# A change to a kernel

A Trainium2 kernel in raw Bass. Each change is traced through the code before it is run; then its result is given, and at the end why.

## The inputs

From the reference program:

~~~python
D_MODEL = 1024
BATCH = 1
SEQ = 256
DEPTH = 1
D_MIX = 512
N_BRANCH = 3
GLA_HEADS = 4
GLA_DK = 64
GLA_DV = 128
GLA_RANK = 16
GLA_TAU = 16.0
GLA_CHUNK = 64
POOL_WINDOWS = (2, 4, 8, 16)
POOL_GROUPS = 4
POOL_GC = D_MIX // POOL_GROUPS
MOBA_HEADS = 8
MOBA_DH = D_MIX // MOBA_HEADS
MOBA_BLOCK = 256
MOBA_TOPK = 3
MOBA_QBLOCK = 128
D_FF = -(-8 * D_MODEL // (3 * 256)) * 256
EPS = 1e-6
NEG = -1e30
IN_SIZES = (GLA_HEADS * GLA_DK, GLA_HEADS * GLA_DK, GLA_HEADS * GLA_DV, GLA_RANK,
            GLA_HEADS * GLA_DV, D_MIX, D_MIX, D_MIX, D_MIX, N_BRANCH * D_MODEL)
D_IN = sum(IN_SIZES)
D_FF_2 = 2816
HEAD_DIM = 64
NSA_HEADS = 8
NSA_KV_GROUPS = 2
NSA_HPG = NSA_HEADS // NSA_KV_GROUPS
CMP_BLOCK = 32
CMP_STRIDE = 16
CMP_HIDDEN = 256
SEL_BLOCK = 64
SEL_TOP_N = 16
SEL_Q_BLOCK = 64
WINDOW = 512
WIN_Q_BLOCK = 128
FOX_HEADS = 8
FOX_Q_BLOCK = 128
MEM_LEN = 256
MEM_HEADS = 4
MEM_HEAD_DIM = D_MODEL // MEM_HEADS
NUM_BUCKETS = 32
MAX_DISTANCE = 128
RMS_EPS = 1e-6
def setup_inputs(seed=0):
    out = dict(first_inputs(seed))
    for name, value in second_inputs(seed + 1).items():
        if name != "x":
            out[name + "_2"] = value
    return out
def setup_inputs(seed=0):
    import zlib
    import numpy as np
    out = dict(_drawn_inputs(seed))
    spreads = {}
    factors = {'gla_b_g': 2.933,
     'ffn1_norm_2': 8.0,
     'mix_norm_2': 8.0,
     'cmp_pos_k_2': 8.0,
     'cmp_pos_v_2': 3.42,
     'mem_q_norm_2': 8.0,
     'mem_kv_norm_2': 8.0,
     'ffn2_norm_2': 23.991,
     'final_norm_2': 8.378}
    for name, (base, spread) in spreads.items():
        noise = np.random.default_rng([zlib.crc32(name.encode()), seed]).standard_normal(out[name].shape)
        drawn = base * np.exp(spread * noise) if base else spread * noise
        out[name] = __import__('jax').numpy.asarray(drawn.astype(out[name].dtype))
    for name, factor in factors.items():
        out[name] = (out[name] * factor).astype(out[name].dtype)
    return out
~~~

## The kernel

This version passes the check below. Parts that the changes do not touch are left out, as marked.

~~~python
import itertools
from contextlib import ExitStack
import numpy as np
import concourse.bass as bass
from concourse import mybir
F32 = mybir.dt.float32
F32R = mybir.dt.float32r
U8 = mybir.dt.uint8
ALU = mybir.AluOpType
ACT = mybir.ActivationFunctionType
AX = mybir.AxisListType.X
NEG = -1e30
EPS = 1e-6
T = 256
D = 1024
FF = 2816
UNIT = 1024
# ... lines 18 to 72 left out
    units, chunks, at, held = [], {}, 0, []
    for name, weight, cols, rows in weight_chunks():
        n = len(cols) * (2 if isinstance(weight, tuple) else 1)
        kt = min(rows // 128, max(1, UNIT // n))
# ... lines 77 to 82 left out
        for name, k0, k, n in itertools.chain(*held):
# ... lines 84 to 89 left out
C_ID, C_CM, C_INV, C_ROW, C_RST = 0, 128, 512, 576, 577
# ... lines 91 to 130 left out
    def did(self, *key):
        self.n += 1
        if Signal.counting:
            self.value[key] = self.n
        assert self.value[key] == self.n, (self.sem.name, key)
        return self.sem, 1
    def at(self, *key):
        return self.sem, self.value.get(key, 0) if Signal.counting else self.value[key]
# ... lines 139 to 141 left out
    def at(self):
        return self.sem, 16 * self.times
# ... lines 144 to 146 left out
    def wait_ge(self, sem, value):
        if self.seen.get(sem.name, 0) < value:
            self.seen[sem.name] = value
            self.e.wait_ge(sem, value)
# ... lines 151 to 158 left out
        self.tiles, self.sem_full, self.sem_out, self.where = tiles, full, out, {}
# ... lines 160 to 162 left out
    def take(self, ring, *key):
        first, n = (0, 4) if ring == "big" else (4, 4)
        b = first + self.turn[ring] % n
        self.turn[ring] += 1
        self.uses[b] += 1
        self.where[key] = (b, self.uses[b])
        return self.tiles[b]
    def tile(self, *key):
        return self.tiles[self.where.get(key, (4, 1))[0]]
    def empty(self, *key):
        b, n = self.where[key]
        return self.sem_out[b], n - 1
# ... lines 175 to 177 left out
    def filled(self, *key):
        return self.sem_full[self.where[key][0]], 1
    def out(self, *key):
        b, n = self.where.get(key, (4, 0))
        return self.sem_out[b], n
    def emptied(self, *key):
        return self.sem_out[self.where.get(key, (4, 0))[0]], 1
class Split:
    def __init__(self, hi, lo, first, ready, second=None):
        self.hi, self.lo, self.first, self.ready, self.second = hi, lo, first, ready, second
    def of(self, f, n):
        hi, lo, first = self.second if self.second and f >= 4 else (self.hi, self.lo, self.first)
        return hi[:, first + f:first + f + n, :], lo[:, first + f:first + f + n, :]
# ... lines 191 to 194 left out
PRODUCTS = {"qk": ("b", "n0"), "g1": ("s", "n0"), "gv": ("a", "n0"), "gr": ("a", "n0"), "pu": ("b", "n0"),
# ... lines 196 to 221 left out
def order(chunks, n_units):
    left, split = {}, [0]
# ... lines 224 to 241 left out
        left[name] = STEPS[name]
# ... lines 243 to 371 left out
def build(nc, io):
    with ExitStack() as ctx:
        def sem(name):
            return ctx.enter_context(nc.semaphore(name))
        ctx.enter_context(nc.sbuf_tensor("slab", [128, ROOM // 4], F32))
# ... lines 377 to 400 left out
        row = fix.new("row", [128, D])
        sm = fix.new("sm", [128, 392])
        stat = fix.new("stat", [128, 64])
        junk = fix.new("junk", [128, 512])
        expo = fix.new("expo", [128, 8])
# ... lines 406 to 410 left out
        ident = cst[:, C_ID:C_ID + 128]
# ... lines 412 to 460 left out
        xe = ff.new("xe", [128, 2, D], off=arena)
        xrow = ff.new("xrow", [128, 2, 512], off=late)
        assert ff.off <= late
        m2 = Region("m2_", arena)
# ... lines 465 to 474 left out
        y2 = m2.new("y", [128, 2, D])
# ... lines 476 to 508 left out
        wide = nc.dram_tensor("wide", [128, 4096], F32).ap()
# ... lines 510 to 518 left out
        def small(stage, n, *key):
            if key not in small_at:
                small_at[key] = small_top[stage]
                small_top[stage] += n
                assert small_top[stage] <= (64 if stage == "all" else 392)
            return sm[:, small_at[key]:small_at[key] + n]
# ... lines 525 to 531 left out
        ps = Banks(banks, [sem(f"bank{i}_full") for i in range(8)], [sem(f"bank{i}_out") for i in range(8)])
# ... lines 533 to 538 left out
        w_hi, w_lo, used = signal("weights_upper"), signal("weights_lower"), signal("unit_multiplied")
        x_hi, x_lo, x_new = signal("features_upper"), signal("features_lower"), signal("x_updated")
        squared, sums, root_v, root = signal("squares"), signal("sums_of_squares"), signal("root_var"), signal("root")
        polish, diag_v, wide_r = signal("root_polish"), signal("root_diagonal"), signal("root_across")
        ones_set, expo_set, warm = signal("ones_set"), signal("exponent_set"), signal("first_table")
        gated = signal("gates_mixed")
# ... lines 545 to 554 left out
        end_v, end_a = signal("end_products"), signal("end_scaled")
        half_done = signal("last_product_first_tokens")
        land = {n: Landing(sem("l_" + n)) for n in (
            "raw0", "xT0", "xT1", "xT2", "xT3", "memT", "x0", "x1", "ident", "cst", "cols", "msk", "wg2", "wpl", "gnw", "row", "alibi", "row2", "pos0", "pos1", "hot",
            "tbl", "w2k0", "w2k1", "w2v", "mem", "decays", "dec", "scr", "wide", "rel0", "rel1", "row3", "ck_out",
            "cv_out", "ck", "cv")}
        land["kvx"] = Landing(sem("l_kvx"), 2)
        land.update({f"w1{i}": Landing(sem(f"l_w1{i}"), 4) for i in range(2)})
        units, chunks, _ = unit_plan()
        plan = list(order(chunks, len(units)))
        ends = {name: chunks[name][-1] for name in chunks}
# ... lines 566 to 593 left out
        norms = [Norm(i, f"n{i}", memx if i == 4 else x) for i in range(7)]
# ... lines 595 to 597 left out
        def x_at(i, n, t):
            return ps.out(f"{SUMMED[i]}{n}", t) if i in SUMMED else x_new.at(i, n, t)
# ... lines 600 to 630 left out
        FEATURES = {"moba": "yc", "fox": "ofox", "win": "onsa"}
# ... lines 632 to 659 left out
        def tensor(q):
            e = q.e
            ps.restart()
            def unit(name, j, u):
                kind, of = PRODUCTS[name]
                xs, ids = parts[of], chunks[name]
                _, kt, n, k0 = units[u]
                hi = slot(whi, u)[:, 0:kt * n].rearrange("p (k n) -> p k n", n=n)
                lo = slot(wlo, u)[:, 0:kt * n].rearrange("p (k n) -> p k n", n=n)
                n_out = {"a": 2, "b": n // 256, "s": 1}[kind]
                if j == 0:
                    for i in range(n_out):
                        ps.take("big", name, i)
                        q.wait_ge(*ps.empty(name, i))
                out = [ps.tile(name, i) for i in range(n_out)]
                first, last = j == 0, j == len(ids) - 1
                if u < NFIRST:
                    for k in range(kt):
                        q.wait_ge(*xs.ready(k0 + k))
                        q.wait_ge(*w_lo.at(u, k))
                        for f in range(n // 128):
                            o = out[f // 2][:, 256 * (f % 2):256 * (f % 2) + 256]
                            c = slice(128 * f, 128 * f + 128)
                            e.matmul(o, hi[:, k, c], xs.h(k0 + k), start=first and k == 0 and f % 2 == 0, stop=False,
                                     skip_group_check=True)
                            e.matmul(o, lo[:, k, c], xs.h(k0 + k), start=False, stop=False, skip_group_check=True)
                            r = e.matmul(o, hi[:, k, c], xs.l(k0 + k), start=False, stop=last and k == kt - 1,
                                         skip_group_check=True)
                    r.then_inc(*used.did(u))
                    return
                for k in range(kt):
                    q.wait_ge(*xs.ready(k0 + k))
                q.wait_ge(*w_lo.at(u, 0))
                if name == "f2dn1" and j >= len(ids) - 2:
                    last_units(j, len(ids) - 1, u, kt, n, k0, out, xs)
                elif kind == "a":
                    for k in range(kt):
                        for t in range(2):
                            o = out[t][:, 0:n]
                            xh = xs.h(k0 + k)[:, t * 128:t * 128 + 128]
# ... lines 700 to 706 stand in the diff
                        c = slice(128 * f, 128 * f + 128)
                        for k in range(kt):
                            e.matmul(o, hi[:, k, c], xs.h(k0 + k), start=first and k == 0 and f % 2 == 0, stop=False,
                                     skip_group_check=True)
                            e.matmul(o, lo[:, k, c], xs.h(k0 + k), start=False, stop=False, skip_group_check=True)
                            r = e.matmul(o, hi[:, k, c], xs.l(k0 + k), start=False, stop=last and k == kt - 1,
                                         skip_group_check=True)
                else:
                    o = out[0][0:n, 0:T]
                    for k in range(kt):
                        e.matmul(o, hi[:, k, :], xs.h(k), start=k == 0, stop=False)
                        e.matmul(o, lo[:, k, :], xs.h(k), start=False, stop=False)
                        r = e.matmul(o, hi[:, k, :], xs.l(k), start=False, stop=k == kt - 1)
# ... lines 720 to 741 stand in the diff
                    s = ps.take("small", "x", tag, (f0 + f) // 2)
                    q.wait_ge(*ps.empty("x", tag, (f0 + f) // 2))
                    for i in range(2):
                        for t in range(2):
# ... lines 746 to 751 stand in the diff
            def across(i):
                q.wait_ge(*ones_set.at())
                q.wait_ge(*diag_v.at(i))
                s = ps.take("small", "across", i)
                q.wait_ge(*ps.empty("across", i))
                for t in range(2):
                    r = e.matmul(s[:, 128 * t:128 * t + 128], ones[:, :], diag[:, t, :], start=True, stop=True)
                r.then_inc(*ps.filled("across", i))
# ... lines 760 to 763 left out
            def gla():
                s = ps.take("small", "gla_logits")
                q.wait_ge(*ps.empty("gla_logits"))
# ... lines 767 to 771 left out
                r.then_inc(*ps.filled("gla_logits"))
                for _ in range(6):
                    yield
                for pr in range(2):
                    for _ in range(4):
                        yield
                    for pair in range(4):
                        ss = [ps.take("small", "gla_level", 2 * pr + par, pair) for par in range(2)]
                        for par in range(2):
                            q.wait_ge(*ps.empty("gla_level", 2 * pr + par, pair))
                        q.wait_ge(*gla_v.at("scaled", pr, pair // 2))
                        for i in range(4):
                            lv, w = 2 * pair + i // 2, slice(128 * (i % 2), 128 * (i % 2) + 128)
                            for par in range(2):
                                pa = slice(64 * par, 64 * par + 64)
                                kk, qq = ((lKQ[pa, lv, w], lKQ[pa, lv, w]) if lv < 7
                                          else (gqk[pa, pr, w], gqk[pa, 2 + pr, w]))
                                r = e.matmul(ss[par][:, 128 * i:128 * i + 128], kk, qq, start=True, stop=True)
                                if i == 3:
                                    r.then_inc(*ps.filled("gla_level", 2 * pr + par, pair))
                        if pair < 3:
                            yield
                    for par in range(2):
                        pa, h = slice(64 * par, 64 * par + 64), 2 * pr + par
                        s = ps.take("small", "gla_cross", h)
                        q.wait_ge(*ps.empty("gla_cross", h))
                        e.matmul(s[:, 0:128], lKQ[pa, 7, 0:128], lKQ[pa, 7, 128:256], start=True,
                                 stop=True).then_inc(*ps.filled("gla_cross", h))
                yield
                yield
                for j in range(2):
                    s = ps.take("small", "gla_values", j)
                    q.wait_ge(*ps.empty("gla_values", j))
# ... lines 805 to 831 left out
            def scores_of(name, pair, qb, score, ready):
                L = 128 * (qb + 1)
                ss = [ps.take("small", name, "scores", qb, g) for g, _ in pair]
# ... lines 835 to 844 left out
            def together(name, score, value, ready, values_ready):
# ... lines 846 to 854 left out
                def values(qb):
# ... lines 856 to 860 left out
                    for f in range(4):
                        for k in range(qb + 1):
                            for half_ in range(2):
                                h = 2 * f + half_
                                r = e.matmul(s[64 * half_:64 * half_ + 64, 128 * f:128 * f + 128], value(h, k),
                                             PTs[qb][:, h * (qb + 1) + k, :], start=f == 0 and k == 0, stop=k == qb,
                                             skip_group_check=True, tile_position=(0, 64 * half_))
# ... lines 868 to 907 left out
            def cmp():
# ... lines 909 to 950 left out
                ss = [ps.take("small", "cmp", "scores", i) for i in range(2)]
# ... lines 952 to 1020 left out
            def gf_tokens():
                yield
                s = ps.take("small", "gf_tokens")
                q.wait_ge(*ps.empty("gf_tokens"))
# ... lines 1025 to 1027 left out
                r.then_inc(*ps.filled("gf_tokens"))
            def mem_head(h):
                s = ps.take("small", "mem", "scores", h)
                q.wait_ge(*ps.empty("mem", "scores", h))
# ... lines 1032 to 1037 left out
                r.then_inc(*ps.filled("mem", "scores", h))
                yield
                yield
                s = ps.take("small", "mem", "turned", h)
                q.wait_ge(*ps.empty("mem", "turned", h))
                q.wait_ge(*normed.at("mem", h))
                for i in range(4):
                    r = e.transpose(s[:, 128 * i:128 * i + 128], cP[:, i // 2, h, 128 * (i % 2):128 * (i % 2) + 128], ident)
                r.then_inc(*ps.filled("mem", "turned", h))
                yield
                s = ps.take("small", "x", "co", h)
                q.wait_ge(*ps.empty("x", "co", h))
                q.wait_ge(*ps.out("mem", "turned", h))
                q.wait_ge(*land["cv"].at())
                for f in range(2):
                    c = slice(256 * h + 128 * f, 256 * h + 128 * f + 128)
# ... lines 1054 to 1056 left out
                r.then_inc(*ps.filled("x", "co", h))
            def first(i):
                for t in range(2):
                    q.wait_ge(*x_at(i, 0, t))
                half(i, 0)
            def second(i):
                for t in range(2):
                    q.wait_ge(*x_at(i, 1, t))
                half(i, 1)
                yield from rest(i)
            def begin():
                q.wait_ge(*ones_set.at())
                for _ in range(20):
                    e.matmul(banks[7][:, 0:128], ones[:, :], ones[:, :], start=True, stop=True)
            def mixed_half(n):
                for t in range(2):
# ... lines 1073 to 1085 stand in the diff
                tasks={"gla": gla, "pool": pool, "moba": moba, "fox": fox, "cmp": cmp, "sel": lambda: selected(0, "sel"),
                       "win": lambda: selected(1, "win"), "rel": rel_bias,
                       "memory": memory, "gf_tokens": gf_tokens, **{f"mem{h}": lambda h=h: mem_head(h) for h in range(4)},
                       "mixed_first": later(lambda: mixed_half(0), 2),
                       "mixed_second": later(lambda: mixed_half(1)),
                       "y_first": once(lambda: y_half(0)), "y_second": once(lambda: y_half(1)),
                       "rest0": lambda: rest(0), "rest1": lambda: rest(1), "rest2": lambda: rest(2),
                       "first3": once(lambda: first(3)), "first5": once(lambda: first(5)), "first6": once(lambda: first(6)),
                       "second3": lambda: second(3), "second5": lambda: second(5), "second6": lambda: second(6)})
        def scalar(q):
            e = q.e
            def split(u):
                if u >= NSPL:
                    q.wait_ge(*used.at(u - NSPL))
# ... lines 1100 to 1105 left out
            def upper(tag, f0, n, scale=None):
                for f in range(f0, f0 + n, 2):
                    hi, _ = parts[tag].of(f, 2)
# ... lines 1109 to 1114 left out
                    if scale is None:
                        e.activation(hi, p2, ACT.Copy).then_inc(*x_hi.did(tag, f // 2))
                    else:
                        q.wait_ge(*land["cols"].at())
                        e.activation(hi[:, 0, :], p2[:, 0, :], ACT.Identity, scale=col(scale, f))
                        e.activation(hi[:, 1, :], p2[:, 1, :], ACT.Identity,
                                     scale=col(scale, f + 1)).then_inc(*x_hi.did(tag, f // 2))
            def half(i, n):
                upper(norms[i].dst, 4 * n, 4, norms[i].name)
            def square(out, in_, accum, *key):
                if squared.n:
                    q.wait_ge(squared.sem, squared.n)
                e.activation(out, in_, ACT.Square, accum_out=accum).then_inc(*squared.did(*key))
# ... lines 1128 to 1131 left out
            def rows_out(name, out):
                m = norm_of(name)
                for t in range(2):
                    o = out[:, t, :]
                    q.wait_ge(*used.at(ends[name]))
                    q.wait_ge(*root.at(m.i))
                    e.activation(o, ps.tile(name, t)[:, 0:o.shape[-1]], ACT.Identity,
                                 scale=m.r[:, t:t + 1]).then_inc(*ps.emptied(name, t))
            def sigmoids(name, out):
                m = norm_of(name)
                for t in range(2):
                    q.wait_ge(*used.at(ends[name]))
# ... lines 1144 to 1155 left out
            def out_rms(i, name, n):
                ss = small("all", 4, "rms", i, "ss")
                for t in range(2):
                    q.wait_ge(*used.at(ends[name]))
                    square(junk[:, :], ps.tile(name, t)[:, :], ss[:, 2 * n + t:2 * n + t + 1], "rms", i, n, t)
# ... lines 1161 to 1169 left out
            def gla():
# ... lines 1171 to 1199 left out
                for j in range(2):
                    s, ss = ps.tile("gla_values", j), small("m1", 4, "gla_ss", j)
# ... lines 1202 to 1229 left out
            def together(name):
                Ps, PTs = PB2[name]
                def softmax_of(qb, heads, *key):
                    nm, total = stat_of(name, "minus", qb), stat_of(name, "sums", qb)
# ... lines 1234 to 1240 left out
                    e.activation(PTs[qb][:, b:b + 4, :], ps.tile(name, "turned", qb, b)[:, :].rearrange("p (i t) -> p i t", i=4),
                                 ACT.Copy).then_inc(*ps.emptied(name, "turned", qb, b))
                def upper_of(qb):
                    if name in FEATURES:
                        w = slice(128 * qb, 128 * qb + 128)
                        if name == "win":
                            src = onsa[:, :, w]
                            q.wait_ge(*ps.out("win", "values", qb))
                        else:
                            src = ps.tile(name, "values", qb)[:, :].rearrange("p (f t) -> p f t", f=4)
                            q.wait_ge(*ps.full(name, "values", qb))
                        hi, _ = parts[FEATURES[name]].of(0, 4)
# ... lines 1253 to 1305 left out
            def gf_tokens():
                yield
                q.wait_ge(*ps.full("gf_tokens"))
                e.activation(gf[:, :, :], ps.tile("gf_tokens")[:, 0:64].rearrange("p (t c) -> p t c", t=2),
                             ACT.Sigmoid).then_inc(*ps.emptied("gf_tokens"))
            def mem_head(h):
                s, mx, total = ps.tile("mem", "scores", h), small("m2", 2, "mem", "peak", h), small("m2", 2, "mem", "sums", h)
                q.wait_ge(*mem_v.at("peak", h))
                for qb in range(2):
                    r = e.activation(cP[:, qb, h, :], s[:, 256 * qb:256 * qb + 256], ACT.Exp, bias=mx[:, qb:qb + 1],
                                     accum_out=total[:, qb:qb + 1])
# ... lines 1317 to 1319 left out
                q.wait_ge(*ps.full("mem", "turned", h))
                e.activation(cPT[:, h, :, :], ps.tile("mem", "turned", h)[:, :].rearrange("p (i t) -> p i t", i=4),
                             ACT.Copy).then_inc(*ps.emptied("mem", "turned", h))
                yield
                upper("co", 2 * h, 2)
            def first(i):
                half(i, 0)
                yield
                for t in range(2):
                    q.wait_ge(*x_at(i, 0, t))
                squares(i, 0)
            def second(i):
                half(i, 1)
                for t in range(2):
                    q.wait_ge(*x_at(i, 1, t))
# ... lines 1335 to 1337 left out
            def new(i, n):
                half(i, n)
                if n:
                    for n in range(2):
                        for t in range(2):
                            q.wait_ge(*x_at(i, n, t))
                        squares(i, n)
            def begin():
                q.wait_ge(*ones_set.at())
                e.activation(junk[:, 0:1], ones[:, 0:1], ACT.Copy).then_inc(*warm.did())
            def squares0(n):
                q.wait_ge(*warm.at())
# ... lines 1350 to 1356 stand in the diff
            def end_first():
                yield
# ... lines 1359 to 1366 stand in the diff
                    q.wait_ge(*used.at(chunks["f2dn1"][-3]))
                    e.activation(xe[:, t, 0:512], xrow[:, t, :], ACT.Identity,
                                 scale=small("all", 1, "end", "r", t)).then_inc(*end_a.did(t))
                q.wait_ge(*end_a.at(1))
                e.dma_start(io["out"].rearrange("a (k p) d -> p (a k) d", p=128)[:, 1, 0:512], xe[:, 1, 0:512]).then_inc(s_out, 16)
            e.dma_start(cols[:, :], io["cols"]).then_inc(land["cols"].sem, 16)
            ended = {"gv": lambda: rows_out("gv", gv), "gr": out_gr, "mv": lambda: rows_out("mv", mv),
# ... lines 1374 to 1386 left out
            run(q, split=split, end=ended,
                do={"begin": begin, **{f"quarter0_{n}": lambda n=n: upper("n0", 2 * n, 2, norms[0].name) for n in range(4)},
                    **{f"squares0_{n}": lambda n=n: squares0(n) for n in range(2)},
                    **{f"new{i}_{n}": lambda i=i, n=n: new(i, n) for i in (1, 2) for n in range(2)},
                    "end": end},
# ... lines 1392 to 1397 left out
        def vector(q):
# ... lines 1399 to 1404 left out
            def lower(tag, f0, n, scale=None):
                for f in range(f0, f0 + n, 2):
                    p2 = (given[tag][0][:, f:f + 2, :] if tag in given
                          else ps.tile("x", tag, f // 2)[:, :].rearrange("p (i t) -> p i t", i=2))
                    hi, lo = parts[tag].of(f, 2)
# ... lines 1410 to 1417 left out
                    r.then_inc(*(x_lo.did(tag, f // 2) if tag in given else ps.emptied("x", tag, f // 2)))
            def half(i, n):
                lower(norms[i].dst, 4 * n, 4, norms[i].name)
            def rstd(y, n, stage, *key):
                v, w = small(stage, n, "rstd", "v", *key), small(stage, n, "rstd", "w", *key)
                q.wait_ge(*root_v.at("power", *key))
                e.tensor_tensor(w, v, y, ALU.mult).then_inc(*polish.did(1, *key))
# ... lines 1425 to 1504 left out
            def sum_of(i):
                ss, s2, r = (small("all", n, "rms", i, w) for n, w in ((4, "ss"), (2, "s2"), (2, "r")))
                e.tensor_tensor(s2, ss[:, 0:2], ss[:, 2:4], ALU.add).then_inc(*sums.did("rms", i))
                rstd(r, 2, "all", "rms", i)
                for n in range(2):
                    for t in range(2):
                        xx, ff_ = x[:, t, 512 * n:512 * n + 512], fb[i][:, t, 512 * n:512 * n + 512]
# ... lines 1512 to 1515 left out
            def out_sum(i, name, n, factor):
                for t in range(2):
                    xx = x[:, t, 512 * n:512 * n + 512]
# ... lines 1519 to 1627 left out
                    e.tensor_tensor(g4, tmp, g4, ALU.mult).then_inc(*gla_v.did("gated", j))
# ... lines 1629 to 1660 left out
            def together(name, ready):
                Ps, PTs = PB2[name]
                def peaks(qb, n, part, *key):
                    L = 128 * (qb + 1)
# ... lines 1665 to 1702 left out
                    e.tensor_copy(PTs[qb][:, b:b + 4, :], ps.tile(name, "turned", qb, b)[:, :].rearrange("p (i t) -> p i t", i=4)
                                  ).then_inc(*ps.emptied(name, "turned", qb, b))
# ... lines 1705 to 1713 left out
                def lower_of(qb, src, signal_, first_):
                    w, tag = slice(128 * qb, 128 * qb + 128), FEATURES[name]
                    hi, lo = parts[tag].of(0, 4)
# ... lines 1717 to 1753 left out
            def cmp():
# ... lines 1755 to 1789 left out
                for qb, n in enumerate((7, 15)):
                    total, rec, cc = (small("m2", 8, "cmp", w, qb) for w in ("sums", "inverse", "gate"))
# ... lines 1792 to 1844 left out
            def out_kv():
                e.tensor_reduce(folding[:, :], ident.rearrange("p (g c) -> p c g", g=4), AX, ALU.add).then_inc(*nsa_v.did("folding"))
                for i in range(2):
                    e.memset(R[i][:, :, 30:32], 0.0)
                q.wait_ge(*used.at(ends["kv"]))
                q.wait_ge(*ps.out("across", 3))
                e.tensor_tensor(kvs[:, :, :], ps.tile("kv", 0)[:, :].rearrange("p (i t) -> p i t", i=2), norms[3].wide(),
                                ALU.mult).then_inc(*ps.emptied("kv", 0))
            def rows_of(i, swapped):
                if swapped:
                    q.wait_ge(*land["kvx"].at())
                else:
                    q.wait_ge(*ps.out("kv", 0))
                    q.wait_ge(*ps.out("pos"))
                for g in range(2):
                    half_ = 1 - g if swapped else g
                    pa = slice(64 * half_, 64 * half_ + 64)
                    src = (kvx if swapped else kvs)[pa, i, half_:half_ + 1]
                    windows = bass.AP(tensor=src.tensor, offset=src.offset, ap=[list(src.ap[0]), [2, 16], [16, 15]])
# ... lines 1864 to 1866 left out
            def out_ksw():
                p2 = ps.tile("ksw", 0)[:, :].rearrange("p (i t) -> p i t", i=2)
                q.wait_ge(*used.at(ends["ksw"]))
                q.wait_ge(*ps.out("across", 3))
                e.tensor_tensor(ksw[:, :, :], p2, norms[3].wide(), ALU.mult).then_inc(*ps.emptied("ksw", 0))
            def mem_head(h):
                mx, total, rec = (small("m2", 2, "mem", w, h) for w in ("peak", "sums", "inverse"))
# ... lines 1874 to 1877 left out
                e.tensor_scalar(mx, mx, -1.0, None, ALU.mult).then_inc(*mem_v.did("peak", h))
                yield
                q.wait_ge(*mem_a.at("exp", h))
                e.reciprocal(rec, total).then_inc(*ps.emptied("mem", "scores", h))
                q.wait_ge(*ps.out("mem", "scores", h))
                e.tensor_tensor(cP[:, :, h, :], cP[:, :, h, :], spread(rec, 256), ALU.mult).then_inc(*normed.did("mem", h))
# ... lines 1884 to 1886 left out
            def first(i):
                half(i, 0)
            def second(i):
                half(i, 1)
                yield from rest(i)
            def begin():
                e.memset(ones[:, :], 1.0).then_inc(*ones_set.did())
            def end_first():
                yield
                for t in range(2):
                    q.wait_ge(*x_at(7, 0, t))
# ... lines 1898 to 1933 stand in the diff
                     "qn": lambda: kept("qn", qn, 0.125), "ksw": out_ksw}
            for n in range(2):
                for i in range(3):
                    ended[f"br{i}{n}"] = lambda i=i, n=n: out_mixed(
                        f"br{i}{n}", i, n, "m", gates, mixed, mtmp, i - 1 if i else None)
                for i in (1, 0):
                    ended[f"up{i}{n}"] = lambda i=i, n=n: out_mixed(f"up{i}{n}", i, n, "y", gg, y2, ytmp, None if i else 1)
# ... lines 1941 to 1953 left out
            run(q, split=split, end=ended,
                do={"begin": begin, **{f"quarter0_{n}": lambda n=n: lower("n0", 2 * n, 2, norms[0].name) for n in range(4)},
                    "sum0": lambda: sum_of(0), "sum1": lambda: sum_of(1),
                    **{f"new{i}_{n}": lambda i=i, n=n: half(i, n) for i in (1, 2) for n in range(2)},
                    "end": end},
# ... lines 1959 to 1964 left out
        def gpsimd(q):
            e = q.e
            def power(y, total, n, mean, stage, *key):
                v = small(stage, n, "rstd", "v", *key)
                e.tensor_scalar(v, total, mean, EPS, ALU.mult, ALU.add).then_inc(*root_v.did("var", *key))
                q.wait_ge(*root_v.at("var", *key))
                q.wait_ge(*expo_set.at())
                e.tensor_tensor(y, v, expo[:, 0:n], ALU.pow).then_inc(*root_v.did("power", *key))
            def rest(i):
                q.wait_ge(*sums.at(i))
# ... lines 1975 to 1977 left out
            def rms(i):
                q.wait_ge(*sums.at("rms", i))
# ... lines 1980 to 1993 left out
            def pool():
                for i in range(2):
                    q.wait_ge(*ps.out("pu", i))
                q.wait_ge(*gla_v.at("gated", 1))
# ... lines 1998 to 2012 left out
                for g in range(4):
                    r = e.tensor_tensor(inv[:, 16 * g:16 * g + 16], (t1, t2)[g % 2][:, g, 16:32],
                                        cst[:, C_INV + 16 * g:C_INV + 16 * g + 16], ALU.mult)
# ... lines 2016 to 2024 left out
            def decay():
                for _ in range(2):
                    yield
                q.wait_ge(*land["dec"].at())
                mask = cst[:, C_CM:C_CM + 128].unsqueeze(1).to_broadcast([128, 8, 128])
                e.tensor_tensor(dec0[:, :, :], dec[:, :, 0:128], mask, ALU.add)
# ... lines 2031 to 2039 stand in the diff
                       "rest2": lambda: rest(2), "second3": lambda: second(3), "second5": lambda: second(5),
                       "second6": lambda: second(6)})
        def sync(q):
            e = q.e
            def load(name, out, in_):
                e.dma_start(out, in_).then_inc(land[name].sem, 16)
            def fetch(u):
                if u < len(units):
                    off, k, n, _ = units[u]
                    src = bass.AP(tensor=io["wflat"].tensor, offset=off, ap=[[k * n, 128], [1, k * n]])
                    e.dma_start(raw[u % NRAW][:, 0:k * n], src).then_inc(s_raw[u % NRAW], 16)
# ... lines 2051 to 2059 left out
            def x_is_new(i):
                for n in range(2):
                    for t in range(2):
                        q.wait_ge(*x_at(i, n, t))
            def row2():
                x_is_new(1)
                load("row2", row[:, :], bcast(io["norm_ffn_post"], D))
            def mixer2():
                q.wait_ge(*land["ck_out"].at())
                q.wait_ge(*land["cv_out"].at())
                for i, n in enumerate(("cmp_pos_k_2", "cmp_pos_v_2")):
# ... lines 2071 to 2076 left out
            def decay():
# ... lines 2078 to 2081 left out
                q.wait_ge(*used.at(ends["f1dn1"]))
# ... lines 2083 to 2085 left out
            def rel_bias():
# ... lines 2087 to 2096 left out
                for qb in range(2):
                    L = 128 * (qb + 1)
                    src = bass.AP(tensor=wide.tensor, offset=255 - 128 * qb, ap=[[4095, 128], [512, 8], [1, L]])
# ... lines 2100 to 2106 left out
            def load_w1():
                yield
                for i, n in enumerate(("cmp_k_w1_2", "cmp_v_w1_2")):
                    src = io[n].rearrange("a (i p) h -> p (a i) h", p=128)
# ... lines 2111 to 2144 left out
            def end():
# ... lines 2146 to 2153 left out
            for i in range(4):
# ... lines 2155 to 2159 left out
                for c, sem in enumerate((land["raw0"].sem, s_raw[0])):
                    src = bass.AP(tensor=io["wflat"].tensor, offset=off + n * c, ap=[[2 * n, 128], [1, n]])
# ... lines 2162 to 2175 left out
        block = ctx.enter_context(nc.Block())
# ... lines 2177 to 2193 left out
def lay_out(inputs):
    arrays = {n: np.ascontiguousarray(inputs[n]) for n in _RAW}
    units, chunks, total = unit_plan()
    flat = np.empty(total, np.float32)
    for name, weight, cols, rows in weight_chunks():
        ws = weight if isinstance(weight, tuple) else (weight,)
        w = np.concatenate([np.asarray(inputs[n])[0][:, cols] for n in ws], 1)
        for u in chunks[name]:
            off, k, n, k0 = units[u]
# ... lines 2203 to 2217 left out
def kernel(**inputs):
# ... lines 2219 to 2222 left out
    io = {n[3:]: nc.dram_tensor(n, a.shape, mybir.dt.from_np(a.dtype), kind="ExternalInput").ap()
          for n, a in arrays.items()}
    io["out"] = nc.dram_tensor("out", (1, T, D), F32, kind="ExternalOutput").ap()
# ... lines 2226 to 2228 left out
~~~

## The check

Each version is built for the chip and then run in the instruction-level simulator with its race detector on. The run must end, and the outputs must be finite and agree with the reference within bounds. A version can fail by a data race, a semaphore race, a deadlock, NaN or inf, wrong values, a read of memory that it has not written, or a refusal by the build. The simulator fills memory that was never written with NaN and refuses most reads of bytes that still belong to an earlier tile. The race detector takes semaphore waits and drains, with what follows from them, as order. Queue order serves between TensorE's matmuls and transposes, except in the row-tile case below; on another engine it does not order a compute instruction's write after an earlier compute instruction's read, whatever the distance. It also counts as data races, when nothing orders them, two engines on one PSUM bank and 32-partition quadrant, reads included; two matmuls from different row tiles of one tiling mode into one bank and quadrant; and two Pool instructions in which different Q7 cores both read or both write the same 16 partitions, the cores being counted from each operand's start partition. A wait on an engine's compute instruction covers its earlier compute instructions. Most reads of SBUF or PSUM bytes last written under another tensor's name are refused, padding included.

## Change 1, to the kernel above

~~~diff
--- before.py
+++ after.py
@@ -700,7 +700,8 @@
                             xl = xs.l(k0 + k)[:, t * 128:t * 128 + 128]
                             e.matmul(o, xh, hi[:, k, :], start=first and k == 0, stop=False)
                             e.matmul(o, xh, lo[:, k, :], start=False, stop=False)
-                            r = e.matmul(o, xl, hi[:, k, :], start=False, stop=last and k == kt - 1)
+                            r = e.matmul(o, xl, hi[:, k, :], start=False, stop=k == kt - 1 and (
+                                j == len(ids) - 3 if (name, t) == ("f2dn1", 1) else last))
                 elif kind == "b":
                     for f in range(n // 128):
                         o = out[f // 2][:, 256 * (f % 2):256 * (f % 2) + 256]
@@ -720,22 +721,26 @@
                 if name != "f2dn1" or j < len(ids) - 2:
                     r.then_inc(*used.did(u))
             def last_units(j, last, u, kt, n, k0, out, xs):
-                def of(v, kv, t):
+                def of(v, kv, t, c, o):
                     h = slot(whi, v)[:, 0:kt * n].rearrange("p (k n) -> p k n", n=n)
                     l = slot(wlo, v)[:, 0:kt * n].rearrange("p (k n) -> p k n", n=n)
                     for k in range(kt):
-                        o = out[t][:, 0:n]
                         xh = xs.h(kv + k)[:, t * 128:t * 128 + 128]
                         xl = xs.l(kv + k)[:, t * 128:t * 128 + 128]
-                        e.matmul(o, xh, h[:, k, :], start=False, stop=False)
-                        e.matmul(o, xh, l[:, k, :], start=False, stop=False)
-                        r = e.matmul(o, xl, h[:, k, :], start=False, stop=v == u and j == last and k == kt - 1)
+                        e.matmul(o, xh, h[:, k, c], start=t == 1 and v == u - 1 and k == 0, stop=False)
+                        e.matmul(o, xh, l[:, k, c], start=False, stop=False)
+                        r = e.matmul(o, xl, h[:, k, c], start=False, stop=v == u and j == last and k == kt - 1)
                     return r
-                r = of(u, k0, 0)
+                r = of(u, k0, 0, slice(0, n), out[0][:, 0:n])
                 if j == last:
-                    r.then_inc(*half_done.did())
-                    of(u - 1, k0 - kt, 1).then_inc(*used.did(u - 1))
-                    of(u, k0, 1).then_inc(*used.did(u))
+                    r.then_inc(*half_done.did("block"))
+                    for i, c in enumerate((slice(0, n // 2), slice(n // 2, n))):
+                        s = ps.take("big", "end", i)
+                        q.wait_ge(*ps.empty("end", i))
+                        r = of(u - 1, k0 - kt, 1, c, s[:, 0:n // 2])
+                        if i:
+                            r.then_inc(*used.did(u - 1))
+                        of(u, k0, 1, c, s[:, 0:n // 2]).then_inc(*(used.did(u) if i else half_done.did("columns")))
             def turned(tag, f0, n, src):
                 q.wait_ge(*land["ident"].at())
                 for f in range(0, n, 2):
@@ -746,6 +751,20 @@
                             r = e.transpose(s[:, 256 * i + 128 * t:256 * i + 128 * t + 128],
                                             src(t)[:, 128 * (f + i):128 * (f + i) + 128], ident)
                     r.then_inc(*ps.filled("x", tag, (f0 + f) // 2))
+            def turned_blocks(tag, f0, src, stands):
+                q.wait_ge(*land["ident"].at())
+                tiles = [ps.take("small", "x", tag, f0 // 2 + b) for b in range(2)]
+                for b in range(2):
+                    q.wait_ge(*ps.empty("x", tag, f0 // 2 + b))
+                for t in range(2):
+                    q.wait_ge(*stands(t))
+                    for b in range(2):
+                        for i in range(2):
+                            f = 2 * b + i
+                            r = e.transpose(tiles[b][:, 256 * i + 128 * t:256 * i + 128 * t + 128],
+                                            src(t)[:, 128 * f:128 * f + 128], ident)
+                        if t:
+                            r.then_inc(*ps.filled("x", tag, f0 // 2 + b))
             def half(i, n):
                 m = norms[i]
                 turned(m.dst, 4 * n, 4, lambda t: m.src[:, t, 512 * n:512 * n + 512])
@@ -1073,13 +1092,10 @@
                     q.wait_ge(*gated.at("m", 2, n, t))
                 turned("mixed", 4 * n, 4, lambda t: mixed[:, t, 512 * n:512 * n + 512])
             def y_half(n):
-                for t in range(2):
-                    q.wait_ge(*gated.at("y", 0, n, t))
-                turned("y", 4 * n, 4, lambda t: y2[:, t, 512 * n:512 * n + 512])
+                turned_blocks("y", 4 * n, lambda t: y2[:, t, 512 * n:512 * n + 512], lambda t: gated.at("y", 0, n, t))
             def new(i, n):
-                for t in range(2):
-                    q.wait_ge(*x_at(i, n, t))
-                half(i, n)
+                turned_blocks(norms[i].dst, 4 * n, lambda t: norms[i].src[:, t, 512 * n:512 * n + 512],
+                              lambda t: x_at(i, n, t))
             run(q, unit=unit,
                 do={"begin": begin,
                     **{f"new{i}_{n}": lambda i=i, n=n: new(i, n) for i in (1, 2) for n in range(2)}},
@@ -1350,7 +1366,7 @@
                 for t in range(2):
                     q.wait_ge(*land[f"x{t}"].at())
                 squares(0, n)
-            es = small("all", 4, "end", "ss")
+            es = small("m2", 5, "end", "ss")
             def last_square(n, t):
                 q.wait_ge(*x_at(7, n, t))
                 square(junk[:, :], x[:, t, 512 * n:512 * n + 512], es[:, 2 * n + t:2 * n + t + 1], "end", n, t)
@@ -1359,8 +1375,11 @@
                 for t in range(2):
                     last_square(0, t)
             def end():
-                for t in range(2):
-                    last_square(1, t)
+                last_square(1, 0)
+                q.wait_ge(*ps.out("end", 0))
+                square(junk[:, 0:256], x[:, 1, 512:768], es[:, 3:4], "end", 1, 1)
+                q.wait_ge(*ps.out("end", 1))
+                square(junk[:, 0:256], x[:, 1, 768:1024], es[:, 4:5], "end", 1, 2)
                 for t in range(2):
                     q.wait_ge(*root.at("end", t))
                     q.wait_ge(*end_v.at("first", t))
@@ -1898,36 +1917,38 @@
                     q.wait_ge(*land["row3"].at())
                     e.tensor_tensor(xrow[:, t, :], x[:, t, 0:512], row[:, 0:512], ALU.mult).then_inc(*end_v.did("first", t))
             def end():
-                es = small("all", 4, "end", "ss")
-                def added(t):
-                    xx = x[:, t, 512:1024]
-                    q.wait_ge(*(used.at(ends["f2dn1"]) if t else half_done.at()))
-                    e.scalar_tensor_tensor(out=xx, in0=ps.tile("f2dn1", t)[:, :], scalar=0.5, in1=xx, op0=ALU.mult,
-                                           op1=ALU.add).then_inc(*ps.emptied("f2dn1", t))
-                def weighed(t):
-                    q.wait_ge(*ps.out("f2dn1", t))
+                es, total = small("m2", 5, "end", "ss"), small("m2", 1, "end", "total")
+                left, right = slice(512, 768), slice(768, 1024)
+                def added(t, c, bank, ready, done):
+                    q.wait_ge(*ready)
+                    e.scalar_tensor_tensor(out=x[:, t, c], in0=bank[:, 0:c.stop - c.start], scalar=0.5,
+                                           in1=x[:, t, c], op0=ALU.mult, op1=ALU.add).then_inc(*done)
+                def weighed(t, c, stands, *key):
+                    q.wait_ge(*stands)
                     q.wait_ge(*used.at(chunks["f2dn1"][-3]))
-                    e.tensor_tensor(xe[:, t, 512:1024], x[:, t, 512:1024], row[:, 512:1024],
-                                    ALU.mult).then_inc(*end_v.did("weighed", t))
-                def sum_of_squares(t):
-                    q.wait_ge(*squared.at("end", 1, t))
-                    e.tensor_tensor(small("all", 1, "end", "s2", t), es[:, t:t + 1], es[:, 2 + t:3 + t],
-                                    ALU.add).then_inc(*sums.did("end", t))
-                def scaled(t):
+                    e.tensor_tensor(xe[:, t, c], x[:, t, c], row[:, c], ALU.mult).then_inc(*end_v.did("weighed", *key))
+                def scaled(t, *key):
                     q.wait_ge(*root.at("end", t))
-                    q.wait_ge(*end_v.at("weighed", t))
+                    q.wait_ge(*end_v.at("weighed", *key))
                     e.tensor_scalar(xe[:, t, 512:1024], xe[:, t, 512:1024], small("all", 1, "end", "r", t), None,
                                     ALU.mult).then_inc(*end_v.did("second", t))
-                added(0)
-                weighed(0)
-                sum_of_squares(0)
-                added(1)
+                added(1, slice(512, 1024), ps.tile("f2dn1", 1), used.at(chunks["f2dn1"][-3]), ps.emptied("f2dn1", 1))
+                added(0, slice(512, 1024), ps.tile("f2dn1", 0), half_done.at("block"), ps.emptied("f2dn1", 0))
+                weighed(0, slice(512, 1024), ps.out("f2dn1", 0), 0)
+                q.wait_ge(*squared.at("end", 1, 0))
+                e.tensor_tensor(small("all", 1, "end", "s2", 0), es[:, 0:1], es[:, 2:3], ALU.add).then_inc(*sums.did("end", 0))
+                q.wait_ge(*ps.out("f2dn1", 1))
+                added(1, left, ps.tile("end", 0), half_done.at("columns"), ps.emptied("end", 0))
+                weighed(1, left, ps.out("end", 0), 1)
+                q.wait_ge(*squared.at("end", 1, 1))
+                e.scalar_tensor_tensor(out=total, in0=es[:, 1:2], scalar=EPS * D, in1=es[:, 3:4], op0=ALU.add,
+                                       op1=ALU.add).then_inc(*sums.did("end", 1))
+                added(1, right, ps.tile("end", 1), used.at(ends["f2dn1"]), ps.emptied("end", 1))
+                weighed(1, right, ps.out("end", 1), 2)
                 rstd(small("all", 1, "end", "r", 0), 1, "all", "end", 0)
-                sum_of_squares(1)
-                weighed(1)
-                scaled(0)
+                scaled(0, 0)
                 rstd(small("all", 1, "end", "r", 1), 1, "all", "end", 1)
-                scaled(1)
+                scaled(1, 2)
             ended = {"qk": lambda: kept("qk", gqk, 0.125), "g1": lambda: few("g1", 16, g1T), "gr": out_gr, "pu": out_pu,
                      "mq": lambda: kept("mq", mq, 0.125), "mk": lambda: kept("mk", mk), "qf": lambda: kept("qf", qf, 0.125),
                      "kf": lambda: kept("kf", kf), "gf": lambda: few("gf", 32, gfT), "kv": out_kv,
@@ -2031,9 +2052,15 @@
                 e.tensor_tensor(dec[:, :, 128:256], dec[:, :, 128:256], mask, ALU.add).then_inc(*fox_g.did("biases"))
                 yield
             def end():
-                for t in range(2):
-                    q.wait_ge(*sums.at("end", t))
-                    power(small("all", 1, "end", "r", t), small("all", 1, "end", "s2", t), 1, 1.0 / D, "all", "end", t)
+                q.wait_ge(*sums.at("end", 0))
+                power(small("all", 1, "end", "r", 0), small("all", 1, "end", "s2", 0), 1, 1.0 / D, "all", "end", 0)
+                q.wait_ge(*sums.at("end", 1))
+                q.wait_ge(*squared.at("end", 1, 2))
+                v, r = small("m2", 1, "end", "total"), small("all", 1, "end", "r", 1)
+                w = small("all", 1, "rstd", "v", "end", 1)
+                e.tensor_scalar(w, small("m2", 5, "end", "ss")[:, 4:5], v, 1.0 / D, ALU.add, ALU.mult).then_inc(*root_v.did("var", "end", 1))
+                q.wait_ge(*root_v.at("var", "end", 1))
+                e.tensor_tensor(r, w, expo[:, 0:1], ALU.pow).then_inc(*root_v.did("power", "end", 1))
             e.memset(expo[:, :], -0.5).then_inc(*expo_set.did())
             run(q, do={"sum0": lambda: rms(0), "sum1": lambda: rms(1), "end": end},
                 tasks={"gla": gla, "pool": pool, "decay": decay, "memory": memory, "rest0": lambda: rest(0), "rest1": lambda: rest(1),
~~~

### Trace

1. The hunks in order.
 - Kind "a" matmuls: `stop` for `("f2dn1", 1)` moves to unit `len(ids) - 3`.
 - `last_units`: token block 1 of the last two units goes to two new big-ring tiles `("end", 0)` and `("end", 1)`, 256 columns each. `half_done` now has two keys.
 - `turned_blocks` is added. It takes two small tiles, then waits per token block. `y_half` and `new` use it.
 - Scalar: `es` is five columns in stage "m2", and the square of block 1 is split in two.
 - Vector `end`: `added`, `weighed`, `scaled` and the sums are reordered and cut by columns.
 - Gpsimd `end`: block 1 gets its own mean and power.

2. Unit counts for f2dn1. FF = 2816 gives 22 k blocks of 128, and n = 512 gives kt = min(22, 1024 // 512) = 2, so there are 11 units, j = 0 to 10. At j = 0 to 8 both blocks accumulate in out[0] and out[1]. Block 1 stops at j = 8 (11 - 3), k = 1. At j = 9, `of(u, k0, 0, ...)` runs block 0 with `start` false, since t is 0. At j = 10 it runs again with the last `stop`. Block 1's units 9 and 10 then run per column half. The first matmul has `t == 1 and v == u - 1 and k == 0`, so it starts; all of unit 10 has v == u, so it adds. The final one stops. Each group has one start in its own bank, and no product is dropped or doubled.

3. Does a start clear bits that another open group needs? The Trainium skill's PSUM page says `first_mm` clears the whole bank over the written quadrants. The big ring has four banks. f2dn1 took two, and the next two takes land on the other two, so out[0], out[1] and both "end" tiles are distinct. The clearing touches only the new banks.

4. Ring release. `take` raises `uses[b]`, and `ps.empty` waits for n - 1 releases. The two banks' earlier holders are released by vector work for products before f2dn1, ahead of `end`. Each new tile is released once, by `ps.emptied("end", i)`, and ("f2dn1", 1) is still released once. Vector `end` needs no later PE work to release those banks, so no cycle forms.

5. Semaphore order on PE. `half_done` reaches 1 at "block" and 2 at "columns". `used.did(u - 1)` is called only at i = 1, after the i = 0 pass has read the slot, and `used.did(u)` follows. The order matches the old numbering, and the skill says matmuls complete in program order, so slots are not freed early.

6. Vector reads of PSUM. The first `added(1, slice(512, 1024), ...)` waits `used.at(chunks["f2dn1"][-3])`. That increment sits on the last matmul of unit 8, which is block 1's, and later PE writes never return to out[1]. While vector reads "end" 0, PE writes "end" 1, a different bank. "end" 0 is read after `half_done` 2, on unit 10's last matmul in that bank. "end" 1 waits `used.at(ends["f2dn1"])`. No bank is shared in time.

7. Is x[:, 1, 512:1024] updated too early? Its earlier PE readers, the norm transposes, precede unit 8 and are covered by the same `used` wait. Scalar's earlier squares feed the sums and root before this product is formed. For the second update, `q.wait_ge(*ps.out("f2dn1", 1))` stands before `added(1, left, ...)` and covers `right` too. Each `weighed` of block 1 waits `ps.out("end", i)`. Same-engine read after write is fenced by a semaphore each time, as the VectorE page requires.

8. Scalar. `last_square(1, 0)` waits for ("f2dn1", 0). The 512:768 square waits `ps.out("end", 0)` and the 768:1024 one waits `ps.out("end", 1)`. The writes of `junk` are chained by the wait on `squared.n` inside `square`. Columns es 0, 1, 2, 3 and 4 are all written before use: vector's block 0 sum waits `squared` ("end", 1, 0), and `total` waits ("end", 1, 1), which covers es 1 and 3. The chain vector left, scalar square, vector total, vector right, scalar square, gpsimd is acyclic.

9. Values. `total` = es1 + EPS * D + es3. Gpsimd forms (es4 + total) / D = mean + EPS, then raises it to -0.5. The old form is total * (1/D) + EPS, which is equal. Gpsimd waits `sums` ("end", 1) and `squared` ("end", 1, 2), and waits on "var" before the power. `w` has the key ("rstd", "v", "end", 1), exactly what `rstd` reads in its polish. `expo_set` was waited on in the first `power`. All operands are SBUF [128, 1] from partition 0, one pointer scalar with an immediate, so neither PSUM nor the Q7 core split is involved.

10. xe overlay. `weighed(1, left, ...)` now writes xe[:, 1, 512:768] while PE still multiplies units 9 and 10. xe starts at `arena`, and these are bytes 6144 to 7168 of each partition there. Earlier code put bytes 2048 to 6144 under the same unit-8 wait. Could the extra bytes hold features of k blocks 18 to 21? If an array of 256 fp32 columns per block starts at the arena, those blocks begin at 18432 bytes, and bytes up to 8192 are blocks 0 to 7, which are finished at unit 8. The region's layout lines are left out, so nothing printed shows a conflict.

11. Small storage. The key ("end", "ss") is requested with 5 columns in "m2" by scalar, vector and gpsimd alike, and `total` adds one. Stage "all" loses five. The m2 limit is 392. Its total cannot be formed from the printed lines; growth is six columns. If m1 reuses those columns, its users lie far upstream of the final product.

12. `turned_blocks`. For n = 1, f0 = 4 gives keys 2 and 3, the same as before, taken in the same order. t = 0 writes columns 0:128 and 256:384 of both tiles after `stands(0)`; t = 1 writes 128:256 and 384:512. `filled` is attached at t = 1, i = 1 for each b, so it covers all four transposes of that tile. Nothing accumulates, so interleaving is harmless. Could waiting for both empties first block? Tile 1's previous holder is four takes back, before tile 0's take, and its consumers would have to place it after tile 0; nothing printed does so.

13. Consumers of changed counters. `end_v` runs first 0 and 1, weighed 0, 1 and 2, second 0 and 1. `scaled(1, 2)` waits for weighed 2, which covers weighed 1. Sync's `end` is left out. Keys "first" and "second" survive, and the counting pass renumbers them.

14. Weighing. The riskiest new access is the early write of xe's left columns beside running matmuls; `q.wait_ge(*used.at(chunks["f2dn1"][-3]))` closes it as far as the lines show. The remaining doubts are the unseen m2 total and the arena layout. The forecast is a pass.

Verdict before the run: it passes the check (chance of passing: 77 in 100).

### Result

The version passed the check. It also gave the right result on a Trainium2 chip.

## Why change 1 passed

A near version failed with a data race:

~~~text
PsumBankConflict: PSUM bank conflict (core 0): DVE READ(ps1) and the earlier PE WRITE(ps1) both use PSUM bank 1, partitions 0-31, and nothing orders them: the earlier instruction is PE instruction #7155 and engine DVE is only synchronized with PE instructions through #7143.
Prior Instruction I-12570 :  PE Matmult out=[dt.float32@ps1_set+256:[[512, 128], [1, 256]]] in=[dt.float32r@whi1_58_set+768:[[1024, 128], [1, 256]], dt.float32r@f_hid_lo_125_set+5504:[[5632, 128], [1, 128]]] start_tensor_calc=False stop_tensor_calc=True tile_size=(128, 128) tile_position=(0, 0)  update:S[unit_multiplied]++1
[cut]
~~~

From that version to this one (the hunks that bear on the fault; one other is left out):

~~~diff
--- before.py
+++ after.py
@@ -701,5 +701,6 @@
                             e.matmul(o, xh, hi[:, k, :], start=first and k == 0, stop=False)
                             e.matmul(o, xh, lo[:, k, :], start=False, stop=False)
-                            r = e.matmul(o, xl, hi[:, k, :], start=False, stop=last and k == kt - 1)
+                            r = e.matmul(o, xl, hi[:, k, :], start=False, stop=k == kt - 1 and (
+                                j == len(ids) - 3 if (name, t) == ("f2dn1", 1) else last))
                 elif kind == "b":
                     for f in range(n // 128):
@@ -721,23 +722,24 @@
                     r.then_inc(*used.did(u))
             def last_units(j, last, u, kt, n, k0, out, xs):
-                def of(v, kv, t, c):
+                def of(v, kv, t, c, o):
                     h = slot(whi, v)[:, 0:kt * n].rearrange("p (k n) -> p k n", n=n)
                     l = slot(wlo, v)[:, 0:kt * n].rearrange("p (k n) -> p k n", n=n)
                     for k in range(kt):
-                        o = out[t][:, c]
                         xh = xs.h(kv + k)[:, t * 128:t * 128 + 128]
                         xl = xs.l(kv + k)[:, t * 128:t * 128 + 128]
-                        e.matmul(o, xh, h[:, k, c], start=False, stop=False, skip_group_check=c.start > 0)
-                        e.matmul(o, xh, l[:, k, c], start=False, stop=False, skip_group_check=c.start > 0)
-                        r = e.matmul(o, xl, h[:, k, c], start=False, stop=v == u and j == last and k == kt - 1,
-                                     skip_group_check=c.start > 0)
+                        e.matmul(o, xh, h[:, k, c], start=t == 1 and v == u - 1 and k == 0, stop=False)
+                        e.matmul(o, xh, l[:, k, c], start=False, stop=False)
+                        r = e.matmul(o, xl, h[:, k, c], start=False, stop=v == u and j == last and k == kt - 1)
                     return r
-                r = of(u, k0, 0, slice(0, n))
+                r = of(u, k0, 0, slice(0, n), out[0][:, 0:n])
                 if j == last:
                     r.then_inc(*half_done.did("block"))
-                    of(u - 1, k0 - kt, 1, slice(0, n // 2))
-                    of(u, k0, 1, slice(0, n // 2)).then_inc(*half_done.did("columns"))
-                    of(u - 1, k0 - kt, 1, slice(n // 2, n)).then_inc(*used.did(u - 1))
-                    of(u, k0, 1, slice(n // 2, n)).then_inc(*used.did(u))
+                    for i, c in enumerate((slice(0, n // 2), slice(n // 2, n))):
+                        s = ps.take("big", "end", i)
+                        q.wait_ge(*ps.empty("end", i))
+                        r = of(u - 1, k0 - kt, 1, c, s[:, 0:n // 2])
+                        if i:
+                            r.then_inc(*used.did(u - 1))
+                        of(u, k0, 1, c, s[:, 0:n // 2]).then_inc(*(used.did(u) if i else half_done.did("columns")))
             def turned(tag, f0, n, src):
                 q.wait_ge(*land["ident"].at())
@@ -1918,7 +1920,7 @@
                 es, total = small("m2", 5, "end", "ss"), small("m2", 1, "end", "total")
                 left, right = slice(512, 768), slice(768, 1024)
-                def added(t, c, ready, done):
+                def added(t, c, bank, ready, done):
                     q.wait_ge(*ready)
-                    e.scalar_tensor_tensor(out=x[:, t, c], in0=ps.tile("f2dn1", t)[:, c.start - 512:c.stop - 512], scalar=0.5,
+                    e.scalar_tensor_tensor(out=x[:, t, c], in0=bank[:, 0:c.stop - c.start], scalar=0.5,
                                            in1=x[:, t, c], op0=ALU.mult, op1=ALU.add).then_inc(*done)
                 def weighed(t, c, stands, *key):
@@ -1931,15 +1933,17 @@
                     e.tensor_scalar(xe[:, t, 512:1024], xe[:, t, 512:1024], small("all", 1, "end", "r", t), None,
                                     ALU.mult).then_inc(*end_v.did("second", t))
-                added(0, slice(512, 1024), half_done.at("block"), ps.emptied("f2dn1", 0))
+                added(1, slice(512, 1024), ps.tile("f2dn1", 1), used.at(chunks["f2dn1"][-3]), ps.emptied("f2dn1", 1))
+                added(0, slice(512, 1024), ps.tile("f2dn1", 0), half_done.at("block"), ps.emptied("f2dn1", 0))
                 weighed(0, slice(512, 1024), ps.out("f2dn1", 0), 0)
                 q.wait_ge(*squared.at("end", 1, 0))
                 e.tensor_tensor(small("all", 1, "end", "s2", 0), es[:, 0:1], es[:, 2:3], ALU.add).then_inc(*sums.did("end", 0))
-                added(1, left, half_done.at("columns"), end_v.did("added"))
-                weighed(1, left, end_v.at("added"), 1)
+                q.wait_ge(*ps.out("f2dn1", 1))
+                added(1, left, ps.tile("end", 0), half_done.at("columns"), ps.emptied("end", 0))
+                weighed(1, left, ps.out("end", 0), 1)
                 q.wait_ge(*squared.at("end", 1, 1))
                 e.scalar_tensor_tensor(out=total, in0=es[:, 1:2], scalar=EPS * D, in1=es[:, 3:4], op0=ALU.add,
                                        op1=ALU.add).then_inc(*sums.did("end", 1))
-                added(1, right, used.at(ends["f2dn1"]), ps.emptied("f2dn1", 1))
-                weighed(1, right, ps.out("f2dn1", 1), 2)
+                added(1, right, ps.tile("end", 1), used.at(ends["f2dn1"]), ps.emptied("end", 1))
+                weighed(1, right, ps.out("end", 1), 2)
                 rstd(small("all", 1, "end", "r", 0), 1, "all", "end", 0)
                 scaled(0, 0)
~~~

The easiest place to break is vector adding the first 256 columns of token block 1 while TensorE still multiplies the other 256. The checker's stated rule, and the Trainium skill's PSUM page, count two engines on one bank and quadrant as a conflict even at disjoint columns.

The near version wrote both halves through `o = out[t][:, c]`, one bank. Its `added(1, left, half_done.at("columns"), ...)` waited only for the left half. The right half's `of(u - 1, ...)` and `of(u, ...)` each issue 2 × 3 = 6 matmuls, so 12 follow the "columns" increment. The message fits: DVE is synchronized through #7143, and the write is #7155, at `ps1_set+256`, with `update:S[unit_multiplied]++1`. The read is likely `added(1, left, ...)`, since the message gives only DVE READ(ps1).

Here `s = ps.take("big", "end", i)` gives each half its own bank, and `added` reads `bank[:, 0:c.stop - c.start]`. Units up to the third from last stay in f2dn1's block 1 bank. They are added to x after `used.at(chunks["f2dn1"][-3])`, when no later matmul of this product writes that bank. The new `start=t == 1 and v == u - 1 and k == 0` opens each fresh group, and the moved `stop` closes the old one.

The trace in hindsight. The forecast was right. Step 6 decided it, with step 3's four distinct banks: "While vector reads "end" 0, PE writes "end" 1, a different bank." Step 2's 22 blocks, kt 2 and 11 units recount.

Step 10 is wrong as a precedent at "Earlier code put bytes 2048 to 6144 under the same unit-8 wait". The unit-8 wait stood before all of xe, bytes 0 to 8192. Only 2048 to 4096, from `weighed(0)`, could be written before the product ended: scalar wrote 0 to 2048 and 4096 to 6144 after `last_square(1, 1)`, and `weighed(1)` followed `added(1)`, which waited for the whole product.

Steps 4, 7, 10, 11 and 12 rested partly on left-out lines: earlier bank holders, earlier squares, arena layout, m2 total, small-ring consumers. The check passing settles those doubts for this build. Step 14 ranked xe above the bank split that the near run shows to be the sharper risk.

To carry over. When an evacuation is cut by columns so that VectorE reads one part while TensorE still writes the other, check that the parts lie in different PSUM banks; a semaphore for one column range does not cover later matmuls in that bank and quadrant.
